# A change to a kernel

A Trainium2 kernel in raw Bass. Each change is traced through the code before it is run; then its result is given, and at the end why.

## The inputs

From the reference program:

~~~python
D_MODEL = 1024
BATCH = 1
SEQ = 256
DEPTH = 4
DEC_BATCH = 8
DEC_SEQ = 1
PAST_LEN = 256
PAGE_SIZE = 128
N_MIXERS = 3
N_LAYERS_A = (DEPTH + 2) // 3
N_LAYERS_B = (DEPTH + 1) // 3
N_LAYERS_C = DEPTH // 3
EPS = 1e-6
A_CHUNK = 128
A_HALF = 3 * D_MODEL
A_GROUPS = 8
A_GROUP_DIM = A_HALF // A_GROUPS
GLA_HEADS = 4
GLA_DK = D_MODEL // 2 // GLA_HEADS
GLA_DV = D_MODEL // GLA_HEADS
GLA_GATE_RANK = 16
GLA_GATE_NORM = 16.0
GLA_CHUNK = 64
GLA_PROJ = 2 * GLA_HEADS * GLA_DK + 2 * GLA_HEADS * GLA_DV + GLA_GATE_RANK
MOBA_HEADS = 16
MOBA_DH = D_MODEL // MOBA_HEADS
MOBA_BLOCK = 256
MOBA_TOPK = 3
MOBA_QBLK = 8
REL_BUCKETS = 32
REL_MAX_DIST = 128
D_FF = -(-8 * D_MODEL // (3 * 256)) * 256
kernel_name = "interleaved_sgu_gla_moba_decoder_step"
~~~

## The kernel

This version passes the check below. Parts that the changes do not touch are left out, as marked.

~~~python
from contextlib import ExitStack
import concourse.bass as bass
from concourse import mybir
import numpy as np
F32 = mybir.dt.float32
F32R = mybir.dt.float32r
I32 = mybir.dt.int32
ALU = mybir.AluOpType
ACT = mybir.ActivationFunctionType
AX = mybir.AxisListType
P = 128
D = 1024
# ... lines 13 to 28 left out
MH, DH = 16, 64
NPAGES = 2
NPOOL = NSAMP * NPAGES * 5 // 4
# ... lines 32 to 41 left out
PAGE_SLOTS = 4
NORM_STEPS = 4
SQ_STEPS = 2 * DC + 1
def need(eng, sem, value):
    if not isinstance(value, int) or value > 0:
        eng.wait_ge(sem, value)
def run_loop(eng, start, end, body, peel=False):
    if peel:
        body(start, True)
        start += 1
    if end - start == 1:
        body(start, False)
    elif start < end:
        with eng.Fori(start, end) as i:
            body(i, False)
def cut(i, size):
    return slice(i * size, (i + 1) * size) if isinstance(i, int) else bass.ds(i * size, size)
def one(i):
    return slice(i, i + 1) if isinstance(i, int) else bass.ds(i, 1)
# ... lines 61 to 71 left out
    def wait(self, eng, name):
        eng.wait_ge(self.sem, self.number[name])
# ... lines 74 to 95 left out
def build(nc, A):
    ph = make_plan()
    with ExitStack() as ctx:
# ... lines 99 to 105 left out
        def sb(name, shape, dt=F32):
            size = int(np.prod(shape[1:])) * 4
# ... lines 108 to 132 left out
        head_of = sb("head_of", [P, MH])
# ... lines 134 to 136 left out
        table = sb("table", [1, NSAMP * NPAGES], I32)
# ... lines 138 to 153 left out
        TAIL = DC * TOK * 4
# ... lines 155 to 194 left out
        strip = over("strip", "acth", TAIL, [P, MH, 2 * P])
        pages = over("pages", "actl", TAIL, [P, PAGE_SLOTS, D])
        q_row = over("q_row", "acth", 0, [P, 2, D])
        prod = over("prod", "actl", 0, [P, 2, D])
        relb = over("relb", "gs", 0, [BUCKETS, NSAMP, MH])
        of_strip = over("of_strip", "gs", 512, [BUCKETS, STRIP + 1])
        rows = over("rows", "gs", 2048, [MH, STRIP + 1])
        of_past = over("of_past", "sqsum", 0, [BUCKETS, SEQ + 1])
        sc = over("sc", "sq", 0, [P, NPAGES, P])
# ... lines 204 to 212 left out
        sp_tok = over("sp_tok", "xh", 5408, [P, NPAGES, NSAMP, 2 * MH])
        scratch = nc.dram_tensor("bias_by_distance", [MH, STRIP + 1], F32)
# ... lines 215 to 225 left out
        sq_done = sem("sq_done")
        ss_done = sem("ss_done")
# ... lines 228 to 266 left out
        keys_landed = [sem(f"keys_landed{s}") for s in range(PAGE_SLOTS)]
        values_landed = [sem(f"values_landed{s}") for s in range(PAGE_SLOTS)]
        bias_landed = sem("bias_landed")
        q_landed = [sem(f"q_landed{b}") for b in range(2)]
# ... lines 271 to 299 left out
        def stream(sp, name):
            pieces, step, n = pieces_of(name)
            base, per = ph[name]["piece"], len(pieces)
            def body(i, shift, between=None):
                for t, (w, c, k, col) in enumerate(pieces):
                    need(sp, w_lo, 2 * per * i + 2 * (base + t - SLOTS + 1))
                    at = i * step + (col + shift)
                    columns = slice(at, at + PW) if isinstance(at, int) else bass.ds(at, PW)
                    sp.dma_start(raw[:, t % SLOTS, 0:k, :], w[:, c:c + k, columns])\
                        .then_inc(raw_landed[t % SLOTS], 16)
                    if between is not None:
                        sp_keys(sp, between + per * i + t)
            if name[0] == "out" and name[1] % 3:
                body(0, 0, ph[name]["piece"] - ph[("in", 2)]["piece"] if name[1] == 2 else None)
                (sp_states if name[1] == 1 else sp_pages)(sp)
                body(1, 0)
            elif name == ("in", 2):
                for i in range(n):
                    body(i, 0, 0)
            elif name[0] == "in" and name[1] % 3 == 0:
                run_loop(sp, 0, n // 2, lambda i, f: body(i, HALF), peel=base == 0)
                run_loop(sp, n // 2, n, lambda i, f: body(i, -HALF))
            else:
                run_loop(sp, 0, n, lambda i, f: body(i, 0))
        def split_hi(act, landed, used, slot, half, k):
            act.wait_ge(raw_landed[slot], landed)
            need(act, mm_done, used)
            side = slice(half * P, half * P + P)
            act.activation(whi[:, slot, 0:k, side], raw[:, slot, 0:k, side], ACT.Copy)\
                .then_inc(w_hi, 1)
        def split_lo(dve, number, slot, half, k):
            dve.wait_ge(w_hi, number)
            side = slice(half * P, half * P + P)
            dve.tensor_tensor(wlo[:, slot, 0:k, side], raw[:, slot, 0:k, side],
                              whi[:, slot, 0:k, side].bitcast(F32), ALU.subtract)\
                .then_inc(w_lo, 1)
        def split_next(eng, name, i, t, half, last=False):
# ... lines 337 to 343 left out
            if eng is nc.vector:
# ... lines 345 to 348 left out
        def tile_mms(pe, bank, slot, half, chunks, rh, rl, c0, depth):
            side = slice(half * P, half * P + P)
            for c in chunks:
                pe.matmul(bank[:, 0:TOK], whi[:, slot, c, side], rh[:, c0 + c, :],
                          start=(c0 + c == 0), stop=False)
                pe.matmul(bank[:, 0:TOK], whi[:, slot, c, side], rl[:, c0 + c, :],
                          start=False, stop=False)
                mm = pe.matmul(bank[:, 0:TOK], wlo[:, slot, c, side], rh[:, c0 + c, :],
                               start=False, stop=(c0 + c == depth - 1))
            return mm
        def sum_squares(pe, norm):
# ... lines 360 to 367 left out
            need(pe, rms_done, norm)
            pe.matmul(SS[:, 0:TOK], ones[:, 0:P], sqsum[:, :], start=True, stop=True)\
                .then_inc(ss_done, 1)
        def turn_tile(pe, turn, func, j):
            pe.wait_ge(func_done, func + 1)
            need(pe, unturned, 2 * (turn - 1))
# ... lines 374 to 378 left out
        def pe_project(pe, name, start, end, turns_from=None, new_norm=None):
# ... lines 380 to 386 left out
            def body(i, first):
                for t in range(2):
                    for half in range(2):
                        pe.wait_ge(w_lo, 4 * i + (2 * (p0 + t) + half + 1))
                        j = 2 * t + half
                        need(pe, bank_read, t0 + 4 * i + j - BANKS + 1)
                        if first and new_norm is not None and j == 0:
                            for c in range(DC):
                                pe.wait_ge(xl_done, DC * new_norm + c + 1)
                                mm = tile_mms(pe, ps[j], t, half, [c], xh, xl, 0, DC)
                        else:
                            mm = tile_mms(pe, ps[j], t, half, range(KC), xh, xl, 0, DC)
                        mm.then_inc(mm_done, 1)
                        if first and new_norm is not None and j == 0:
                            sum_squares(pe, new_norm)
                        if turns_from is not None and not (first and j == 0):
                            turn(i, j - 1)
            run_loop(pe, start, end, body, peel=turns_from is not None or new_norm is not None)
            if turns_from is not None:
                turn(end - 1, BANKS - 1)
        def pe_out(pe, name):
# ... lines 408 to 412 left out
            def body(i, first):
                for t, (_, c0, k, _) in enumerate(pieces):
                    panel = t // (per // 2)
                    for half in range(2):
                        pe.wait_ge(w_lo, 2 * per * i + (2 * (at["piece"] + t) + half + 1))
                        j = 2 * panel + half
                        if c0 == 0:
                            need(pe, bank_read, at["tile"] + 4 * i + j - BANKS + 1)
                        if first and panel == 0 and half == 0:
                            for c in range(k):
                                pe.wait_ge(al_done, acts["act"] + c0 + c + 1)
                                mm = tile_mms(pe, ps[j], t % SLOTS, half, [c], acth, actl, c0, depth)
                        else:
                            mm = tile_mms(pe, ps[j], t % SLOTS, half, range(k), acth, actl, c0, depth)
                        mm.then_inc(mm_done, 1)
            run_loop(pe, 0, steps, body, peel=True)
# ... lines 429 to 433 left out
        def new_chunk_vector(dve, norm, gain, m, j, tile, tile_wait, add):
# ... lines 435 to 440 left out
            if norm is None:
                return
            need(dve, xl_done, DC * norm + m - 1)
            dve.wait_ge(bank_read, tile + 1)
            dve.tensor_scalar(xg[:, j % 2, :], chunk(x, m),
                              cols[:, one(m + gain)], None, ALU.mult).then_inc(gained, 1)
# ... lines 447 to 461 left out
        def vector_out(dve, name):
# ... lines 463 to 465 left out
            def body(i, last):
                for t in range(per):
                    for half in range(2):
                        whole = t % (per // 2) == per // 2 - 1
                        j = 2 * (t // (per // 2)) + half
                        if whole:
                            new_chunk_vector(dve, norm, gain_of(name), 4 * i + j, j,
                                             at["tile"] + 4 * i + j,
                                             (mm_done, mm_value(name, i, j)), True)
                        if half == 0:
                            split_next(dve, name, i, t, half, last)
                        if whole and norm is not None:
                            new_chunk_lo(dve, norm, 4 * i + j, j)
                        if half == 1:
                            split_next(dve, name, i, t, half, last)
            if norm is None:
                body(0, False)
                body(1, True)
            else:
                run_loop(dve, 0, 2, lambda i, f: body(i, False))
        def scalar_out(act, name):
            at = ph[name]
            per = len(pieces_of(name)[0])
            def body(i, last):
                for t in range(per):
                    for half in range(2):
                        if half == 0:
                            split_next(act, name, i, t, half, last)
                        if has_norm(name) and t % (per // 2) == per // 2 - 1:
                            j = 2 * (t // (per // 2)) + half
                            new_chunk_scalar(act, at["norm"], 4 * i + j, j)
                        if half == 1:
                            split_next(act, name, i, t, half, last)
            if not has_norm(name):
                body(0, False)
                body(1, True)
            else:
                run_loop(act, 0, 2, lambda i, f: body(i, False))
        def pool_squares(pool, name):
# ... lines 505 to 507 left out
            need(pool, ss_done, norm)
            pool.memset(sqsum[:, :], 0.0).then_inc(sq_done, 1)
            for_tiles = at["tile"]
            def body(m, first):
                pool.wait_ge(bank_read, m + (for_tiles + 1))
                pool.tensor_tensor(sq[:, :], chunk(x, m), chunk(x, m), ALU.mult)\
                    .then_inc(sq_done, 1)
                pool.wait_ge(sq_done, 2 * m + (base + 2))
                pool.tensor_tensor(sqsum[:, :], sqsum[:, :], sq[:, :], ALU.add).then_inc(sq_done, 1)
                pool.wait_ge(sq_done, 2 * m + (base + 3))
            run_loop(pool, 0, DC, body)
        def scalar_rms(act, norm):
            act.wait_ge(ss_done, norm + 1)
            need(act, rinv_done, norm)
# ... lines 522 to 527 left out
        def vector_up(dve, layer):
# ... lines 529 to 536 left out
            def body(i, first):
                if first:
                    vector_rinv(dve, at["norm"] - 1)
                for j in range(2):
                    need(dve, func_done, f0 + 2 * i + j - 1)
                    dve.wait_ge(mm_done, mm_value(name, i, j))
                    dve.tensor_tensor(tbuf[:, j, :], ps[j][:, 0:TOK], rinv[:, :], ALU.mult)\
                        .then_inc(bank_read, 1)
                    split_next(dve, name, i, 0, j)
                for j in range(2):
                    dve.wait_ge(func_done, f0 + 2 * i + j + 1)
                    dve.tensor_tensor(gs[:, j, :], gbuf[:, j, :], rinv[:, :], ALU.mult)\
                        .then_inc(gs_done, 1)
                for j in range(2):
                    dve.wait_ge(gs_done, g0 + 2 * i + j + 1)
                    dve.wait_ge(mm_done, mm_value(name, i, 2 + j))
                    need(dve, al_done, a0 + 2 * i + j - 1)
                    dve.tensor_tensor(abuf[:, j, :], ps[2 + j][:, 0:TOK], gs[:, j, :], ALU.mult)\
                        .then_inc(bank_read, 1)
                    if j == 1:
                        act_lo(i, 0)
                    split_next(dve, name, i, 1, j)
                act_lo(i, 1)
            run_loop(dve, 0, FC // 2, body, peel=True)
        def scalar_up(act, layer):
# ... lines 562 to 564 left out
            def body(i, first):
                if first:
                    scalar_rms(act, at["norm"] - 1)
                for j in range(2):
                    split_next(act, name, i, 0, j)
                    act.wait_ge(bank_read, t0 + 4 * i + j + 1)
                    if not first:
                        act.wait_ge(gs_done, g0 + 2 * i + j - 1)
                    act.activation(gbuf[:, j, :], tbuf[:, j, :], ACT.Silu).then_inc(func_done, 1)
                for j in range(2):
                    split_next(act, name, i, 1, j)
                    act.wait_ge(bank_read, t0 + 4 * i + 2 + j + 1)
                    act.activation(chunk(acth, 2 * i + j), abuf[:, j, :], ACT.Copy)\
                        .then_inc(ah_done, 1)
            run_loop(act, 0, FC // 2, body, peel=True)
# ... lines 580 to 594 left out
            act.dma_start(own[:, :], A["c_own"]).then_inc(const_landed, 16)
            act.dma_start(head_of[:, :], A["c_head_of"]).then_inc(const_landed, 16)
            act.dma_start(table[:, :], A["page_table"].rearrange("(o b) n -> o (b n)", o=1))\
                .then_inc(table_landed, 16)
        def pe_load(pe):
            pe.wait_ge(const_landed, 64)
            pe.wait_ge(cols_landed, 64)
            pe.transpose(TURN[0][:, 0:70], col_rows[:, :], ident[0:70, 0:70]).then_inc(cols_turned, 1)
            pe.wait_ge(in_landed, 32)
            for m in range(DC):
                need(pe, bank_read, m - BANKS + 1)
                bank = ps[m % BANKS]
                for b in range(NBLK):
                    pe.transpose(bank[:, b * P:(b + 1) * P], xin[:, b, m * P:(m + 1) * P], ident[:, :])
                pe.transpose(bank[:, SEQ:TOK], xin[0:NSAMP, NBLK, m * P:(m + 1) * P],
                             ident[0:NSAMP, 0:NSAMP]).then_inc(tile_made, 1)
        def vector_load(dve):
            dve.memset(eps[:, :], EPS).then_inc(ones_done, 1)
            dve.memset(ones[:, :], 1.0).then_inc(ones_done, 1)
            for half in range(2):
                split_lo(dve, half + 1, 0, half, KC)
            dve.wait_ge(cols_turned, 1)
            dve.tensor_copy(cols[:, :], TURN[0][:, 0:70]).then_inc(cols_done, 1)
            dve.wait_ge(cols_done, 1)
            for m in range(DC):
                new_chunk_vector(dve, 0, 0, m, m, m, (tile_made, m + 1), False)
                if m:
                    new_chunk_lo(dve, 0, m - 1, m - 1)
            new_chunk_lo(dve, 0, DC - 1, DC - 1)
            for half in range(2):
                split_lo(dve, half + 3, 1, half, KC)
        def scalar_load(act):
            for half in range(2):
                split_hi(act, 16, 0, 0, half, KC)
            for m in range(DC):
                new_chunk_scalar(act, 0, m, m)
                act.activation(x_sq[:, m, :], x[:, m, :], ACT.Square).then_inc(x_sq_done, 1)
            for half in range(2):
                split_hi(act, 16, 0, 1, half, KC)
        def vector_in(dve, name, start, end, whole=False, stats_of=None, norm_v=False,
                      sum_keys=False, first_of_phase=False):
            at = ph[name]
            def body(i, first):
                for t in range(2):
                    if first and first_of_phase and t == 0:
                        vector_rinv(dve, at["norm"] - 1)
                    for j in (2 * t, 2 * t + 1):
                        dve.wait_ge(mm_done, mm_value(name, i, j))
                        out = chunk(feat, 4 * i + j) if whole else tbuf[:, j, :]
                        if not whole:
                            need(dve, func_done, at["func"] + 4 * i + j - BANKS + 1)
                        dve.tensor_tensor(out, ps[j][:, 0:TOK], rinv[:, :], ALU.mult)\
                            .then_inc(bank_read, 1)
                        split_next(dve, name, i, t, j % 2)
# ... lines 649 to 660 stand in the diff
            dve.wait_ge(unturned, 8 * i + (2 * ph[name]["turn"] + 8))
            for b in range(NBLK + 1):
                src = vt[:, b, cut(i, 4 * P)] if b < NBLK else vts[:, cut(i, 4 * P)]
                n = P if b < NBLK else NSAMP
                dve.bn_stats(stats[0:n, b, one(i), :].rearrange("p a s -> p (a s)"), src)\
                    .then_inc(stats_done, 1)
        def scalar_in(act, name, start, end, func, turns=False, into_feat=None, reads_feat=False,
                      norm_v=False, first_of_phase=False):
            at = ph[name]
            partial = name[1] % 3 == 1
            def finish_turn(i, j):
                step = i + (-start)
                q = 4 * step + (at["turn"] + j)
                act.wait_ge(turned, q + 1)
                m = 4 * step + j
                if partial:
                    prompts, samples = v_tok, vs_tok
                else:
                    prompts, samples = vt, vts
                bank = TURN[j % 2]
                act.activation(prompts[:, :, cut(m, P)],
                               bank[:, 0:SEQ].rearrange("p (b t) -> p b t", b=NBLK), ACT.Copy)\
                    .then_inc(unturned, 1)
                act.activation(samples[:, cut(m, P)], bank[0:NSAMP, SEQ:SEQ + P], ACT.Copy)\
                    .then_inc(unturned, 1)
            def body(i, first):
                for t in range(2):
                    if first and first_of_phase and t == 0:
                        scalar_rms(act, at["norm"] - 1)
                    for j in (2 * t, 2 * t + 1):
                        split_next(act, name, i, t, j % 2)
                        if func is None:
                            continue
                        act.wait_ge(bank_read, at["tile"] + 4 * i + j + 1)
                        src = chunk(feat, 4 * i + j) if reads_feat else tbuf[:, j, :]
                        if turns:
                            need(act, turned, 4 * (i + (-start)) + (at["turn"] + j - BANKS + 1))
                            out = gbuf[:, j, :]
                        else:
                            out = chunk(feat, 4 * i + (j + into_feat))
                        act.activation(out, src, func).then_inc(func_done, 1)
                        if turns and not (first and j == 0):
                            finish_turn(i, j - 1)
                    if norm_v and t == 0:
                        scalar_norm_v(act, i + (-start))
            if turns and name[1]:
                act.wait_ge(stored, 16 * (0, 1, 2, 6)[name[1]])
            run_loop(act, start, end, body, peel=turns or first_of_phase)
            if turns:
                finish_turn(end - 1, BANKS - 1)
        def sgu_number(layer):
            return layer // 3
        def pool_sgu(pool, layer):
            s = sgu_number(layer)
            at = ph[("in", layer)]
            need(pool, tile_made, 1) if layer == 0 else pool.wait_ge(mm_done, 2 * at["piece"])
# ... lines 717 to 741 left out
            pool.tensor_scalar(v, v, moments[0:NSAMP, NBLK, 0:1], lninv[0:NSAMP, NBLK:NBLK + 1],
                               ALU.subtract, ALU.mult).then_inc(samples_normed, 1)
            pool.wait_ge(samples_normed, n + 1)
            pool.tensor_tensor(v, v, ln_gain[0:NSAMP, :], ALU.mult).then_inc(samples_normed, 1)
# ... lines 746 to 749 left out
        def vector_moments(dve, layer):
# ... lines 751 to 760 left out
            for b in range(NBLK + 1):
                n = P if b < NBLK else NSAMP
                dve.wait_ge(lninv_done, (NBLK + 1) * s + b + 1)
                dve.scalar_tensor_tensor(out=lnshift[0:n, b:b + 1], in0=moments[0:n, b, 0:1],
                                         scalar=-1.0, in1=lninv[0:n, b:b + 1], op0=ALU.mult,
                                         op1=ALU.mult).then_inc(lnshift_done, 1)
            dve.wait_ge(ln_landed, 32 * (s + 1))
            dve.wait_ge(w00_landed, 16 * (s + 1))
            dve.tensor_tensor(ws_diag[:, :, :],
                              ident[0:NSAMP, 0:NSAMP].unsqueeze(1).broadcast_to([NSAMP, GROUPS, NSAMP]),
                              w00[:, :].unsqueeze(2).broadcast_to([NSAMP, GROUPS, NSAMP]), ALU.mult)\
# ... lines 772 to 777 left out
        def vector_norm_v(dve, s, step):
# ... lines 779 to 781 left out
            for n, (row, op) in enumerate(((ln_gain, ALU.mult), (ln_bias, ALU.add))):
# ... lines 783 to 795 left out
        def pe_sgu(pe, layer):
# ... lines 797 to 806 left out
            for c in range(HC):
                g = c // GC
                bank = ps[c % BANKS]
                side = slice(c * P, (c + 1) * P)
                need(pe, bank_read, at["tile"] + c - BANKS + 1)
# ... lines 812 to 818 left out
        def vector_sgu(dve, layer):
# ... lines 820 to 827 left out
            for c in range(HC):
# ... lines 829 to 837 left out
                dve.tensor_tensor(mixbuf[:, j, :], mixbuf[:, j, :], feat[:, c, :], ALU.mult)\
# ... lines 839 to 841 left out
        def scalar_sgu(act, layer):
# ... lines 843 to 851 left out
            def body(i, first):
                for j in range(BANKS):
                    act.wait_ge(mixed, 4 * i + (HC * s + j + 1))
                    act.activation(chunk(acth, 4 * i + j), mixbuf[:, j, :], ACT.Copy)\
                        .then_inc(ah_done, 1)
            run_loop(act, 0, HC // BANKS, body)
# ... lines 858 to 867 left out
        def vector_final(dve):
            base = made_before(DEPTH - 1) + HC
            for m in range(DC):
                dve.wait_ge(tile_made, base + m + 1)
                bank = ps[m % BANKS]
                side = slice(m * P, (m + 1) * P)
# ... lines 874 to 885 left out
            for b in range(NBLK + 1):
# ... lines 887 to 889 left out
                dve.scalar_tensor_tensor(out=yout[0:n, b, :], in0=ytok[0:n, b, :],
                                         scalar=small[0:n, 8 + b:9 + b], in1=gain_fin[0:n, :],
                                         op0=ALU.mult, op1=ALU.mult).then_inc(y_done, 1)
# ... lines 893 to 960 left out
        def pe_gla(pe):
# ... lines 962 to 1000 left out
            for i in range(DC):
# ... lines 1002 to 1007 left out
                h, side = i // 2, slice(i * P, (i + 1) * P)
# ... lines 1009 to 1032 left out
        def scores(pe, banks, k, q, name):
            for h in range(GH):
                for b in range(NBLK):
                    at = (h % 2) * SEQ + b * P
                    side = slice(b * P, (b + 1) * P)
# ... lines 1038 to 1040 left out
        def vector_gate(dve):
            did, wt = gla_v.did, gla_t.wait
            wt(dve, "gl")
            did(dve.tensor_tensor(gl[:, :], ps[7][0:RANK, 0:TOK], rinv[0:RANK, :], ALU.mult), "gl")
# ... lines 1045 to 1050 left out
            did(dve.tensor_scalar(zt[:, :, :], zt[:, :, :], 0.0, 1.0 / GATE_NORM, ALU.min, ALU.mult),
# ... lines 1052 to 1054 left out
            did(dve.scalar_tensor_tensor(out=loga[:, :, :], in0=loga[:, :, :],
                                         scalar=-1.0 / GATE_NORM, in1=zt[:, :, :], op0=ALU.mult,
# ... lines 1057 to 1059 left out
            for h in range(GH):
                did(dve.tensor_tensor_scan(cum[:, h, :], ones[:, 0:SEQ], loga[:, h, 0:SEQ], 0.0,
                                           ALU.mult, ALU.add), f"cum{h}")
# ... lines 1063 to 1071 left out
        def vector_gla(dve):
# ... lines 1073 to 1083 left out
            for lv, m in enumerate(LEVELS):
# ... lines 1085 to 1095 left out
                did(dve.tensor_tensor(halves_of(qf, m)[:, :, 1, :], halves_of(qc, m)[:, :, 1, :],
                                      halves_of(decay[lv % 2], m)[:, :, 1, :], ALU.mult), f"qf{lv}")
# ... lines 1098 to 1104 left out
                for h in range(GH):
                    gla_s.wait(dve, f"sm{lv}_{h}")
                    did(dve.scalar_tensor_tensor(
                        out=states[:, lv % 4, h, :], in0=v_row[:, lv % 2, h * DV:(h + 1) * DV],
                        scalar=feat[:, GH + h, SEQ + lv:SEQ + lv + 1], in1=states[:, lv % 4, h, :],
                        op0=ALU.mult, op1=ALU.add), f"sn{lv}_{h}")
# ... lines 1111 to 1123 left out
            for i in range(DC):
# ... lines 1125 to 1130 left out
                need(dve, al_done, G0["act"] + i - 1)
                did(dve.scalar_tensor_tensor(out=feat[:, DC + i, :], in0=feat[:, DC + i, :],
                                             scalar=cols[:, 68 + i % 2:69 + i % 2],
                                             in1=head_std[:, i // 2, :], op0=ALU.mult, op1=ALU.mult),
                    f"og{i}")
                gla_v.wait(dve, f"og{i}")
                dve.tensor_tensor(abuf[:, i % 2, :], feat[:, DC + i, :], feat[:, 2 * DC + i, :],
                                  ALU.mult).then_inc(a_done, 1)
# ... lines 1139 to 1221 left out
        def pool_gla(pool):
# ... lines 1223 to 1231 left out
            for lv in range(-1, len(LEVELS)):
                if lv < LV[-1]:
# ... lines 1234 to 1237 left out
                    if n == 1:
                        ws(pool, "edk")
                        ws(pool, "kc")
                        did(pool.tensor_tensor(kd[:, :, :], kc[:, :, :], decay[1][:, :, :],
                                               ALU.mult), "kd")
# ... lines 1243 to 1247 left out
                if lv >= 0:
# ... lines 1249 to 1254 left out
                    did(pool.tensor_tensor(halves_of(kf, m)[:, :, 0, :], halves_of(kc, m)[:, :, 0, :],
                                           halves_of(decay[lv % 2], m)[:, :, 0, :], ALU.mult),
# ... lines 1257 to 1260 left out
        def sp_states(sp):
# ... lines 1262 to 1284 left out
            for slot in range(4):
                sp.wait_ge(state_stored[slot], 32)
        M0, IN2 = ph[("mix", 2)], ph[("in", 2)]
        NPG = NSAMP * NPAGES
        MP = MH // 2
        SUMS_FROM, SUMS = 3, 4
        SUMS_LEFT = NPG - SUMS * (3 * DC // 4 - SUMS_FROM)
        extras = {0: ["bs"], 2: ["sl", "sln", "smx"], 3: ["sri", "spn", "own"], 4: ["np"]}
        moba_v = Steps(sem("moba_vector"),
                       ["rows", "rowneg", "spz", "nk", "z0", "z1"]
                       + [n for k in range(MP + 5) for n in (
                           ([f"ri{k - 1}", f"na{k - 1}", f"nb{k - 1}"] if 1 <= k <= MP else [])
                           + ([f"oc{k - 3}"] if 3 <= k < MP + 3 else [])
                           + ([f"la{k}", f"lb{k}", f"mxa{k}", f"mxb{k}"] if k < MP else [])
                           + extras.get(k, [])
                           + ([f"lo{k - 5}"] if k >= 5 else []))]
                       + ["ext", "os"])
        moba_s = Steps(sem("moba_scalar"),
                       [n for k in range(MP + 4) for n in (
                           ([f"{n}{k}_{e}" for n in ("ea", "eb") for e in range(2)] if k < MP else [])
                           + ([f"pt{k - 1}"] if 1 <= k <= MP else [])
                           + {2: ["sex"], 3: ["spt0", "spt1"]}.get(k, [])
                           + ([f"hi{k - 4}"] if k >= 4 else []))])
        moba_t = Steps(sem("moba_tensor"),
                       ["rows"] + [n for k in range(MP + 4) for n in (
                           ([f"s{k}"] if k < MP else []) + ([f"pv{k - 4}"] if k >= 4 else [])
                           + ([f"t{k - 1}"] if 1 <= k <= MP else [])
                           + ([f"o{k - 2}"] if 2 <= k < MP + 2 else [])
                           + {0: ["bs", "zn"], 2: ["sct"], 3: ["spt", "pnt"]}.get(k, []))]
                       + ["os"])
        keys_multiplied = sem("keys_multiplied")
        keys_summed = sem("keys_summed")
        SB, ACC, MISC, TB, OB = allps[:, 0:2, :], allps[:, 2:4, :], ps[4], allps[:, 5:7, :], ps[7]
        BLOCKS = ((0, SEQ), (SEQ, SEQ + P))
        def load_page(eng, n):
            page = n % NPG
            cache = A["cache_k"] if n < NPG else A["cache_v"]
            number = eng.value_load(table[0:1, page:page + 1], min_val=0, max_val=NPOOL - 1)
            eng.dma_start(pages[:, n % PAGE_SLOTS, :], cache[0][bass.ds(number, 1), :, :, :]
                          .rearrange("a p h d -> p (a h d)"))\
                .then_inc((keys_landed if n < NPG else values_landed)[n % PAGE_SLOTS], 16)
        def by_key(g, n):
            last = strip[:, 2 * g:2 * g + 2, n - 1:n]
            return bass.AP(tensor=last.tensor, offset=last.offset,
                           ap=[last.ap[0], last.ap[1], [-1, n]])
        def pool_moba(pool):
            pool.wait_ge(mm_done, 2 * IN2["piece"])
            pool.wait_ge(ss_done, IN2["norm"])
            for b in range(NSAMP):
                pool.dma_start(relb[:, b, :], A["rel_bias"]).then_inc(bias_landed, 16)
            pool.dma_start(of_strip[:, 0:STRIP], A["c_of_strip"]).then_inc(bias_landed, 16)
            pool.dma_start(of_past[:, :], A["c_of_past"]).then_inc(bias_landed, 16)
            pool.wait_ge(unturned, 2 * (IN2["turn"] + DC))
            pool.dma_start(q_scratch.ap(), vts[:, 0:D]).then_inc(scratch_landed, 16)
            pool.wait_ge(scratch_landed, 16)
            for b in range(2):
                pool.dma_start(q_row[:, b, :], q_scratch.ap()[b:b + 1, :].broadcast_to([P, D]))\
# ... lines 1342 to 1353 stand in the diff
                        .then_inc(scratch_landed, 16)
                if n == 3:
                    pool.wait_ge(scratch_landed, 32)
                    shifted = bass.AP(tensor=scratch.ap().tensor, offset=0,
                                      ap=[[1, P], [STRIP + 1, MH], [1, 2 * P]])
                    pool.dma_start(strip[:, :, :], shifted).then_inc(strip_landed, 16)
                if n % NPAGES == NPAGES - 1 and b + 2 < NSAMP:
                    pool.wait_ge(keys_multiplied, n + 1)
                    pool.dma_start(q_row[:, b % 2, :], q_scratch.ap()[b + 2:b + 3, :]
                                   .broadcast_to([P, D])).then_inc(q_landed[b % 2], 16)
            pool.wait_ge(unturned, 2 * (IN2["turn"] + 3 * DC))
            for name, at in (("k_new", D), ("v_new", 2 * D)):
                store(pool, A[name + "_prompt"][0, 0].rearrange("(b p) h d -> p b (h d)", p=P),
                      vt[:, :, at:at + D])
                store(pool, A[name + "_sample"][0].rearrange("b o h d -> (b o) (h d)"),
                      vts[:, at:at + D])
        def sp_keys(sp, piece):
            if piece == 3:
                sp.wait_ge(table_landed, 16)
                sp.wait_ge(mm_done, 2 * IN2["piece"])
                for n in range(PAGE_SLOTS):
                    load_page(sp, n)
            if piece >= 9:
                for n in (2 * piece - 14, 2 * piece - 13):
                    sp.wait_ge(keys_multiplied, n - PAGE_SLOTS + 1)
                    load_page(sp, n)
        def sp_pages(sp):
            sp.wait_ge(table_landed, 16)
            for n in range(NPG - 2, 2 * NPG):
                page = n - NPG
                if page < 0:
                    sp.wait_ge(keys_multiplied, n - PAGE_SLOTS + 1)
                elif page < PAGE_SLOTS:
                    sp.wait_ge(keys_multiplied, n - PAGE_SLOTS + 1)
                else:
                    moba_t.wait(sp, f"pv{(page - PAGE_SLOTS) // NPAGES}")
                load_page(sp, n)
        def pe_rows(pe):
            pe.wait_ge(bias_landed, 16 * (NSAMP + 2))
            moba_t.did(pe.matmul(ps[7][0:MH, 0:STRIP], relb[:, 0, :], of_strip[:, 0:STRIP],
                                 start=True, stop=True), "rows")
        def vector_rows(dve):
            moba_t.wait(dve, "rows")
# ... lines 1397 to 1402 stand in the diff
                .then_inc(keys_summed, 1)
        def pe_moba(pe):
            did, wv, ws = moba_t.did, moba_v.wait, moba_s.wait
            pe.wait_ge(bank_read, M0["tile"])
            for k in range(MP + 4):
                if k < MP:
                    if k:
                        wv(pe, f"lb{k - 1}")
                    for e in range(2):
                        r = slice(DH * e, DH * e + DH)
                        pe.matmul(SB[:, e, 0:SEQ], feat[r, k, P:SEQ], feat[r, DC + k, 0:SEQ],
                                  start=True, stop=True, skip_group_check=True)
                        mm = pe.matmul(SB[:, e, SEQ:SEQ + P], feat[r, k, 0:P], feat[r, DC + k, 0:P],
                                       start=True, stop=True, skip_group_check=True)
                    did(mm, f"s{k}")
                if k >= 4:
                    b = k - 4
                    if b == 0:
                        wv(pe, "np")
                        ws(pe, "spt1")
                        for e in range(2):
                            pe.matmul(ACC[:, e, :], new_p[:, :],
                                      vts[:, 2 * D + e * 512:2 * D + (e + 1) * 512], start=True,
                                      stop=False, skip_group_check=True)
                    r = slice(32 * (b // 2), 32 * (b // 2) + 32)
                    for pg in range(NPAGES):
                        n = NPAGES * b + pg
                        pe.wait_ge(values_landed[n % PAGE_SLOTS], 16 * (n // PAGE_SLOTS + 1))
                        for e in range(2):
                            mm = pe.matmul(ACC[r, e, :], sp_tok[:, pg, b, :],
                                           pages[:, n % PAGE_SLOTS, e * 512:(e + 1) * 512],
                                           start=False, stop=(b % 2 == 1 and pg == NPAGES - 1),
                                           skip_group_check=True,
                                           tile_position=(0, 32 * (b // 2)))
                    did(mm, f"pv{b}")
                if 1 <= k <= MP:
                    g = k - 1
                    wv(pe, f"nb{g}")
                    if g:
                        ws(pe, f"pt{g - 1}")
                    for e in range(2):
                        for t in range(3):
                            mm = pe.transpose(TB[:, e, t * P:(t + 1) * P],
                                              logit[:, g % 2, e, t * P:(t + 1) * P], ident[:, :])
                    did(mm, f"t{g}")
                if 2 <= k < MP + 2:
                    g = k - 2
                    ws(pe, f"pt{g}")
                    if g == 0:
                        pe.wait_ge(unturned, 2 * (IN2["turn"] + 3 * DC))
                    if g:
                        wv(pe, f"oc{g - 1}")
                    for e in range(2):
                        h, r = 2 * g + e, slice(DH * e, DH * e + DH)
# ... lines 1457 to 1465 left out
                if k == 0:
                    did(pe.matmul(MISC[:, 0:SEQ + 1], relb[:, :, :].rearrange("p b h -> p (b h)"),
                                  of_past[:, :], start=True, stop=True, skip_group_check=True), "bs")
# ... lines 1469 to 1471 left out
                if k == 2:
                    wv(pe, "bs")
                    pe.wait_ge(keys_summed, NPG)
                    for pg in range(NPAGES):
                        mm = pe.transpose(MISC[:, pg * P:(pg + 1) * P], sc[:, pg, :], ident[:, :])
                    did(mm, "sct")
                if k == 3:
                    wv(pe, "spn")
                    for pg in range(NPAGES):
# ... lines 1481 to 1490 left out
        def vector_moba(dve):
            did, wt, ws = moba_v.did, moba_t.wait, moba_s.wait
# ... lines 1493 to 1495 left out
            did(dve.tensor_tensor(new_qk[:, :, :], feat[:, 0:DC, SEQ:TOK], feat[:, DC:2 * DC, SEQ:TOK],
                                  ALU.mult), "nk")
            moba_v.wait(dve, "nk")
            for e in range(2):
                did(dve.tensor_scalar(new_z[:, :, :, e], new_qk[:, :, :].rearrange("p c b -> p b c"),
                                      halves[:, e:e + 1], None, ALU.mult), f"z{e}")
            dve.wait_ge(strip_landed, 16)
            for k in range(MP + 5):
                if 1 <= k <= MP:
# ... lines 1505 to 1508 left out
                    for n, (lo, hi) in enumerate(BLOCKS):
                        inverse = softs[:, i, 2, n, :].unsqueeze(2).broadcast_to([P, 2, hi - lo])
                        did(dve.tensor_tensor(logit[:, i, :, lo:hi], logit[:, i, :, lo:hi], inverse,
                                              ALU.mult), f"n{'ab'[n]}{g}")
# ... lines 1513 to 1516 left out
                if k < MP:
# ... lines 1518 to 1521 left out
                    for n, (lo, hi) in enumerate(BLOCKS):
                        did(dve.scalar_tensor_tensor(
                            out=logit[:, i, :, lo:hi], in0=SB[:, :, lo:hi], scalar=scale,
                            in1=by_key(k, hi - lo), op0=ALU.mult, op1=ALU.add), f"l{'ab'[n]}{k}")
# ... lines 1526 to 1529 left out
                if k == 0:
                    wt(dve, "zn")
                    did(dve.tensor_copy(sbias[:, :], MISC[:, 0:SEQ + 1]), "bs")
                if k < 2:
                    left = -(-SUMS_LEFT // 2)
                    for n in range(NPG)[NPG - SUMS_LEFT:][k * left:(k + 1) * left]:
                        b = n // NPAGES
                        vector_sum_keys(dve, n, n % 2, slice(b * MH, (b + 1) * MH), n % NPAGES)
                if k == 2:
                    wt(dve, "sct")
                    did(dve.scalar_tensor_tensor(
                        out=slog[:, 0:SEQ], in0=MISC[:, 0:SEQ], scalar=scale, in1=sbias[:, 0:SEQ],
                        op0=ALU.mult, op1=ALU.add), "sl")
                    did(dve.scalar_tensor_tensor(
                        out=slog[:, SEQ:SEQ + 1], in0=MISC[:, 384:385], scalar=scale,
                        in1=sbias[:, SEQ:SEQ + 1], op0=ALU.mult, op1=ALU.add), "sln")
# ... lines 1546 to 1548 left out
                if k == 3:
# ... lines 1550 to 1552 left out
                    did(dve.tensor_scalar(slog[:, :], slog[:, :], small[:, 2:3], None, ALU.mult),
                        "spn")
                    moba_v.wait(dve, "spn")
                    did(dve.tensor_scalar(new_own[:, :], own[:, :], slog[:, SEQ:SEQ + 1], None,
                                          ALU.mult), "own")
# ... lines 1558 to 1566 left out
            did(dve.tensor_tensor(ext[:, :].rearrange("p (h d) -> p h d", h=MH),
                                  ACC[:, :, :].rearrange("p e (h d) -> p (e h) d", d=DH),
                                  head_of[:, :].unsqueeze(2).broadcast_to([P, MH, DH]), ALU.mult),
# ... lines 1570 to 1576 left out
        def scalar_moba(act):
            did, wt, wv = moba_s.did, moba_t.wait, moba_v.wait
            for k in range(MP + 4):
# ... lines 1580 to 1598 left out
                if k == 3:
                    wt(act, "pnt")
                    for e in range(2):
                        did(act.activation(
                            sp_tok[:, :, e::2, MH * e:MH * e + MH],
                            MISC[:, 0:SEQ].rearrange("p (g b e h) -> p g b e h", g=NPAGES, e=2, h=MH)
# ... lines 1605 to 1639 left out
        def _(act):
            scalar_setup(act)
            scalar_load(act)
            for layer in range(DEPTH):
                name = ("in", layer)
                if layer % 3 == 0:
                    scalar_in(act, name, 0, 6, ACT.Gelu, turns=True, first_of_phase=True)
# ... lines 1647 to 1650 left out
                elif layer % 3 == 1:
                    scalar_rank(act)
                    scalar_in(act, name, 0, 2, None, first_of_phase=True)
# ... lines 1654 to 1658 left out
                else:
                    scalar_in(act, name, 0, 6, ACT.Copy, turns=True, reads_feat=True,
                              first_of_phase=True)
# ... lines 1662 to 1692 left out
        def _(dve):
            vector_load(dve)
            for layer in range(DEPTH):
                name = ("in", layer)
                if layer % 3 == 0:
                    vector_in(dve, name, 0, 6, stats_of=True, first_of_phase=True)
# ... lines 1699 to 1702 left out
                elif layer % 3 == 1:
                    vector_rank(dve)
                    vector_in(dve, name, 0, 2, whole=True, first_of_phase=True)
# ... lines 1706 to 1708 left out
                else:
                    vector_in(dve, name, 0, SUMS_FROM, whole=True, first_of_phase=True)
                    vector_rows(dve)
                    vector_in(dve, name, SUMS_FROM, 6, whole=True, sum_keys=True)
# ... lines 1713 to 1717 left out
def _constants():
# ... lines 1719 to 1729 left out
    return {
        "c_ident": np.eye(P, dtype=f),
        "c_halves": (np.arange(P)[:, None] // DH == np.arange(2)[None]).astype(f),
        "c_own": (np.arange(P)[:, None] // MH == np.arange(NSAMP)[None]).astype(f),
        "c_head_of": (np.arange(P)[:, None] % MH == np.arange(MH)[None]).astype(f),
# ... lines 1735 to 1742 left out
_OUTS = [("y_prompt", (1, SEQ, D)), ("y_sample", (NSAMP, 1, D)),
         ("k_new_prompt", (1, 1, SEQ, MH, DH)), ("v_new_prompt", (1, 1, SEQ, MH, DH)),
         ("k_new_sample", (1, NSAMP, 1, MH, DH)), ("v_new_sample", (1, NSAMP, 1, MH, DH)),
# ... lines 1746 to 1762 left out
~~~

## The check

Each version is built for the chip and then run in the instruction-level simulator with its race detector on. The run must end, and the outputs must be finite and agree with the reference within bounds. A version can fail by a data race, a semaphore race, a deadlock, NaN or inf, wrong values, a read of memory that it has not written, or a refusal by the build. The simulator fills memory that was never written with NaN and refuses most reads of bytes that still belong to an earlier tile.

## Change 1, to the kernel above

~~~diff
--- before.py
+++ after.py
@@ -649,12 +649,16 @@
                         if sum_keys:
                             at_b = MH * NPAGES * (i + (-start)) + MH * (j // 2)
                             vector_sum_keys(dve, SUMS * (i + (-start)) + j, j % 2,
-                                            bass.ds(at_b, MH), j % NPAGES)
+                                            slice(at_b, at_b + MH), j % NPAGES)
                     if norm_v and t == 1:
                         vector_norm_v(dve, sgu_number(name[1]), i + (-start))
                     if stats_of is not None and t == 0 and not first:
                         vector_stats(dve, name, i + (-1))
-            run_loop(dve, start, end, body, peel=first_of_phase or stats_of is not None)
+            if sum_keys:
+                for i in range(start, end):
+                    body(i, False)
+            else:
+                run_loop(dve, start, end, body, peel=first_of_phase or stats_of is not None)
             if stats_of is not None:
                 vector_stats(dve, name, end - 1)
         def vector_stats(dve, name, i):
@@ -1342,12 +1346,6 @@
                     .then_inc(q_landed[b], 16)
             for n in range(NPG):
                 b = n // NPAGES
-                pool.wait_ge(q_landed[b % 2], 16 * (b // 2 + 1))
-                pool.wait_ge(keys_landed[n % PAGE_SLOTS], 16 * (n // PAGE_SLOTS + 1))
-                if n >= 2:
-                    pool.wait_ge(keys_summed, n - 1)
-                pool.tensor_tensor(prod[:, n % 2, :], pages[:, n % PAGE_SLOTS, :],
-                                   q_row[:, b % 2, :], ALU.mult).then_inc(keys_multiplied, 1)
                 if n == 0:
                     moba_v.wait(pool, "rowneg")
                     pool.dma_start(scratch.ap()[:, 0:STRIP], rows[:, 0:STRIP])\
@@ -1397,6 +1395,12 @@
             moba_v.did(dve.tensor_copy(rows[:, P - 1:STRIP], ps[7][0:MH, P - 1:STRIP]), "rows")
             moba_v.did(dve.memset(rows[:, 0:P - 1], NEG), "rowneg")
         def vector_sum_keys(dve, n, slot, column, page):
+            b = n // NPAGES
+            dve.wait_ge(q_landed[b % 2], 16 * (b // 2 + 1))
+            dve.wait_ge(keys_landed[n % PAGE_SLOTS], 16 * (n // PAGE_SLOTS + 1))
+            need(dve, keys_summed, n - 1)
+            dve.tensor_tensor(prod[:, slot, :], pages[:, n % PAGE_SLOTS, :], q_row[:, b % 2, :],
+                              ALU.mult).then_inc(keys_multiplied, 1)
             dve.wait_ge(keys_multiplied, n + 1)
             dve.tensor_reduce(sc[:, page, column], prod[:, slot, :]
                               .rearrange("p (h d) -> p h d", h=MH), AX.X, ALU.add)\
~~~

### Trace

1. The diff in order.
 - Hunk 1a: the `sc` column index in `vector_in` becomes `slice(at_b, at_b + MH)` instead of `bass.ds`.
 - Hunk 1b: with `sum_keys`, steps 3 to 5 run as a Python loop instead of through `run_loop`.
 - Hunk 2: `pool_moba` loses its waits on `q_landed`, `keys_landed` and `keys_summed`, and the multiply into `prod`.
 - Hunk 3: `vector_sum_keys` gains the waits on `q_landed` and `keys_landed`, the `need` on `keys_summed`, and the multiply that increments `keys_multiplied`.

2. Indices. For i=3, j=0: n=0, at_b=0, page 0. For i=4, j=3: n=7, at_b=32+16=48, and b=3 gives 16·3=48, page 1. For i=5, j=3: n=11, at_b=80, b=5. All are Python integers, so `n // NPAGES` and `keys_landed[n % PAGE_SLOTS]` can index Python lists; the unrolling makes that possible. The tail calls pass n=12..15 with columns 96 and 112. All 128 columns of both pages are written.

3. Operands. `prod`, `pages` and `q_row` are SBUF tensors over 128 partitions, and two fp32 SBUF inputs starting at partition 0 share a quadrant. The operation is legal on VectorE.

4. Does `prod` reuse hold on one engine? `need(dve, keys_summed, n - 1)` skips for n=0 and 1. At n=2 it waits for 1, so the reduce of n=0 in slot 0 is complete. At n=15 it waits for 14, so n=13 in slot 1 is complete. The reduce then waits `keys_multiplied, n + 1`, the semaphore the Trainium skill's VectorE page requires for a same-engine read after write. Closed by those two waits.

5. Is the first `prod` write ordered after the old readers of `actl`? The pool used `mm_done` at `2 * IN2["piece"]`. VectorE has already waited for later `mm_done` values in steps 0 to 2, and the tensor page states that matmuls complete in program order. Closed by `dve.wait_ge(mm_done, mm_value(name, i, j))`.

6. Do landing semaphores race? Page n+4 is issued after `keys_multiplied` reaches n+1, which follows the VectorE wait for page n. A `q_row` row for b+2 is issued after `keys_multiplied, n + 1` at odd n, so both reads of row b are complete. The counts 16·(n//4+1) and 16·(b//2+1) match one DMA each per turn.

7. Can SP and VectorE block each other? Pages 0 to 3 are issued at piece 3. At piece 9, SP loads n=4,5 after 1 and 2 multiplications, which occur at i=3, t=0. Piece 10 then issues, and pages 6,7 need 3 and 4 multiplications, from i=3, t=1. Pages 8,9 at piece 11 need 5 and 6, from i=4, t=0. Pages 10,11 at piece 12 need 7 and 8. With the two raw slots that the printed loops index, each split piece is issued before VectorE needs it. Pages 12 and 13 need 9 and 10; `sp_pages` asks 11 and 12 for pages 14 and 15, and 13 to 16 for the first values. The tail at k=0 and k=1 supplies those. No cycle appears.

8. Can the pool block the first multiply? The pool needs `unturned` for the first eight tiles, finished by ScalarE around its step 2, before VectorE reaches step 3. At n=0 the pool waits for `rowneg`, which `vector_rows` issues before step 3. At n=3 the strip DMA precedes the wait for four multiplications. No cycle.

9. Which orders went away with the removed pool waits? The old loop ended at n=15 with `keys_summed` ≥ 14. Sum 13 is made in `vector_moba` at k=0, after `wt(dve, "zn")`. PE's list places `"bs"` before `"zn"`. The pool therefore left the loop only after PE's `"bs"` matmul had finished.

10. Where does the pool end now? For n=12..15, b+2 is 8 or 9, so the last `q_row` branch is n=11, waiting for `keys_multiplied` 12. That is met at i=5 of `vector_in`, before `vector_moba` starts. The remaining wait is `unturned, 2 * (IN2["turn"] + 3 * DC)`, met by the end of the input phase's turns. Neither covers the `"bs"` matmul.

11. Does the pool then touch what `"bs"` reads? `of_past = over("of_past", "sqsum", 0, [BUCKETS, SEQ + 1])` lies in `sqsum`, and PE reads `of_past[:, :]` at k=0 of `pe_moba`. The pool's next norm runs `need(pool, ss_done, norm)` and then `pool.memset(sqsum[:, :], 0.0)`. That `ss_done` value counts earlier norms, and `pool_moba` already waited for `IN2["norm"]`, so it appears already met. Lines 505 to 507 are left out; `at`, `norm` and `base` used below must be defined there. No printed line orders this memset after the `"bs"` matmul.

12. Are the two close in time? PE issues its final input turn, waits for all input banks to be read, runs four score matmuls and then `"bs"`. The pool issues four stores after the final turn is copied out and reaches the memset. Both follow the same event with nothing between them, so the memset may overlap or precede the read. If it precedes, the past bias becomes zero, but the unordered pair is met first.

13. Is `sc`, which lies over `sq`, exposed likewise? The pool's square write waits for `bank_read` of the next output tile, which comes after the matmuls late in the attention. That path stays ordered.

14. Weighing: indices, slots, landing counts and the SP schedule all close. The removed `keys_summed` wait also ordered the pool's `sqsum` memset after PE's read of `of_past`, and no printed line replaces it. The pool's call site is left out, so a wait there remains possible. The forecast is a data race between GpSimd's memset and the TensorE read.

Verdict before the run: it fails with a data race (chance of passing: 17 in 100).

### Result

The version failed with a data race.

~~~text
RaceCondition: Single-core race (core 0)
WRITE(sqsum_62) without proper synchronization with prior op READ(of_past_134) which is PE instruction #6715, but this WRITE is only synchronized with PE instructions through #6710.
Prior Instruction I-8756 :  PE Matmult out=[dt.float32@banks_set+2048:[[4096, 128], [1, 257]]] in=[dt.float32@of_past_134_set:[[257, 32], [1, 257]], dt.float32@relb_131_set:[[128, 32], [1, 128]]] start_tensor_calc=True stop_tensor_calc=True tile_size=(32, 128) tile_position=(0, 0)  update:S[moba_tensor]++1
Current Instruction I-1542 :  PL Memset wait:S[ss_done]>=5 out=[dt.float32@sqsum_62_set:[[264, 128], [1, 264]]] mode=Const constant=0  update:S[sq_done]++1
~~~

## Trying a fix

Step 11 found this fault: the GpSimd Memset of `sqsum_62` is covered through PE #6710, while the `of_past_134` read is #6715. Its wait, `ss_done` >= 5, does not cover `"bs"`. Waiting for `"bs"` at the end of `pool_moba` supplies the order and delays none of its DMAs.

~~~diff
--- before.py
+++ after.py
@@ -1366,4 +1366,5 @@
                 store(pool, A[name + "_sample"][0].rearrange("b o h d -> (b o) (h d)"),
                       vts[:, at:at + D])
+            moba_t.wait(pool, "bs")
         def sp_keys(sp, piece):
             if piece == 3:
~~~

The new wait follows every DMA that `pool_moba` issues, so PE can reach `"bs"` without anything further from GpSimd and no cycle forms. `"bs"` is a step of `moba_t`, incremented by the reading matmul itself, so the memset comes after it. Later `sq` writes still follow `bank_read`, well after `"sct"`. The remaining risk is another order that the removed waits gave, in a left-out line or hidden behind this first race. Chance of passing: 85 in 100.

The patched version passed the check.

The run confirms that waiting for `"bs"` closes the race and that the moved multiply passes the whole check; the patched version was not run on a chip. The patch cures the fault and keeps every hunk of the change. It gives up only GpSimd's freedom to run on before the matmul ends, which the memset may not use. The `sq` order that the try names rests partly on left-out lines that set the tile base.

## Why change 1 failed

The deciding rule is that engines run independently, so two that touch the same bytes, at least one of them writing, need an order between them; the Trainium skill's architecture overview calls unsynchronized access a real hazard. Before the change the pool's wait for 14 sums gave that order through VectorE's wait for `"zn"`, a job apart from protecting `prod`. A chip could have zeroed `of_past` under the matmul and lost the past bias; not run there.

The trace in hindsight. The forecast was right, by the reported cause. Steps 9 to 11 decided it and hold. The result settles the doubt in step 14 about a wait at the left-out pool call site: none ordered the pair.

Step 7 holds in asking 13 to 16 for the first values, since `n - PAGE_SLOTS + 1` gives those for n=16 to 19. Its split timing leans on two raw slots, though `SLOTS` is not printed. Step 13's "late in the attention" rests partly on left-out lines that set the tile base. The patched version passed, so neither hid a second fault that the check sees.

To carry over. When a wait is removed because its work moved to another engine, find what the old engine touches next, through every overlaid buffer name, and check whether that wait also ordered those bytes.
